# A change to a kernel

A Trainium2 kernel in Tile. Each change is traced through the code before it is run; then its result is given, and at the end why.

## The inputs

From the reference program:

~~~python
D_MODEL = 1024
BATCH = 1
SEQ = 512
DEPTH = 1
CHUNK = 64
QBLK = 128
N_MIXERS = 4
N_MEM = 256
ATT_HEADS = 16
ATT_HD = D_MODEL // ATT_HEADS
ML_HEADS = 4
ML_DK = D_MODEL // 2 // ML_HEADS
ML_DV = D_MODEL // ML_HEADS
GLA_HEADS = 4
GLA_DK = D_MODEL // 2 // GLA_HEADS
GLA_DV = D_MODEL // GLA_HEADS
GLA_RANK = 16
GLA_TAU = 16.0
XA_HEADS = 4
XA_HD = D_MODEL // XA_HEADS
D_FF = 2816
CONV_W = 3
DN_ALPHA = (2.0 * DEPTH) ** 0.25
DN_BETA = (8.0 * DEPTH) ** -0.25
LN_EPS = 1e-5
RMS_EPS = 1e-6
FOX_F_BIAS = 2.0
ML_F_BIAS = 3.0
SB_IN = 3 * D_MODEL
FOX_IN = 3 * D_MODEL + ATT_HEADS
ML_WIDTHS = [ML_HEADS * ML_DK, ML_HEADS * ML_DK, ML_HEADS * ML_DV, ML_HEADS * ML_DV, ML_HEADS, ML_HEADS]
GLA_WIDTHS = [GLA_HEADS * GLA_DK, GLA_HEADS * GLA_DK, GLA_HEADS * GLA_DV, GLA_HEADS * GLA_DV, GLA_RANK]
F32 = jnp.float32
DEPTH_2 = 2
N_A = DEPTH_2 // 2
N_B = DEPTH_2 - N_A
EPS = 1e-6
D_FF_2 = ((8 * D_MODEL + 3 * 256 - 1) // (3 * 256)) * 256
SSM_EXPAND = 2
CONV_W_2 = 4
def setup_inputs(seed=0):
    out = dict(first_inputs(seed))
    for name, value in second_inputs(seed + 1).items():
        if name != "x":
            out[name + "_2"] = value
    return out
def setup_inputs(seed=0):
    import zlib
    import numpy as np
    out = dict(_drawn_inputs(seed))
    spreads = {}
    factors = {'ffn_conv_b': 3.667, 'cmp_pos_k_2': 7.18}
    for name, (base, spread) in spreads.items():
        noise = np.random.default_rng([zlib.crc32(name.encode()), seed]).standard_normal(out[name].shape)
        drawn = base * np.exp(spread * noise) if base else spread * noise
        out[name] = __import__('jax').numpy.asarray(drawn.astype(out[name].dtype))
    for name, factor in factors.items():
        out[name] = (out[name] * factor).astype(out[name].dtype)
    return out
~~~

## The kernel

This version passes the check below. Parts that the changes do not touch are left out, as marked.

~~~python
import math
from contextlib import ExitStack
import numpy as np
import concourse.bass as bass
import concourse.tile as tile
from concourse import mybir
from concourse.masks import make_identity
from concourse._compat import with_exitstack
F32 = mybir.dt.float32
FR = mybir.dt.float32r
BF = mybir.dt.bfloat16
AF = mybir.ActivationFunctionType
ALU = mybir.AluOpType
AX = mybir.AxisListType
P = 128
T = 512
D = 1024
NT = 4
NK = 8
ALPHA = 2.0 ** 0.25
LN_EPS = 1e-5
RMS_EPS = 1e-6
NEG = -1e30
STAG = 5
NL = 4
NRAW, NWH = 4, 6
FFN_GROUPS = (6, 8, 8)
NFF = 22
MOD_ORDER = (0, 1, 2, 3, 4, 5, 12, 13, 6, 7, 8, 9, 10, 11)
COLS = {}
def _col_layout():
    at = 0
    for name, n in (("ln_g", 24), ("ln_b", 24), ("ffn_conv", 132), ("ffn_conv_b", 44),
                    ("npre_mix", 16), ("npre_ffn", 16), ("npost_mix", 16), ("npost_ffn", 16),
                    ("kv_norm", 8), ("mod_b", 96), ("kv_mod_b", 16),
                    ("ssm_conv", 96), ("ssm_conv_b", 24), ("ssm_norm", 16), ("ssm_d", 16)):
        COLS[name] = (at, n)
        at += n
    return at
NCOLS = _col_layout()
class Stream:
    def __init__(self, nc, pool, plan, raw_bufs, hl_bufs, ahead):
        self.nc, self.pool, self.plan = nc, pool, plan
        self.rb, self.hb, self.ahead = raw_bufs, hl_bufs, ahead
        self.at = 0
        self.n_dma = 0
        self.n_split = 0
        self.raw = {}
        self.hl = {}
        self.hook = None
    def _dma(self, i):
        name, ap, w = self.plan[i]
        t = self.pool.tile([P, 1024], F32, name=f"raw{i}", tag="raw", bufs=NRAW)
        self.nc.sync.dma_start(t[:, :w], ap)
        self.raw[i] = t
    def _split(self, i):
        w = self.plan[i][2]
        t = self.raw.pop(i)
        h = self.pool.tile([P, 1024], FR, name=f"wh{i}", tag="wh", bufs=self.hb)
        l = self.pool.tile([P, 1024], FR, name=f"wl{i}", tag="wl", bufs=self.hb)
        self.nc.scalar.copy(h[:, :w], t[:, :w])
        self.nc.vector.tensor_sub(l[:, :w], t[:, :w], h[:, :w].bitcast(F32))
        self.hl[i] = (h, l)
    def fill(self, upto):
        upto = min(upto, len(self.plan) - 1)
        while self.n_split <= upto:
            while self.n_dma <= self.n_split:
                self._dma(self.n_dma)
                self.n_dma += 1
            self._split(self.n_split)
            self.n_split += 1
    def group(self, names, aheads):
        at = self.at
        return [self.take(n, a, at) for n, a in zip(names, aheads)]
    def take(self, name, ahead=None, oldest=None):
        i = self.at
        assert self.plan[i][0] == name, (self.plan[i][0], name)
        self.fill(i + (self.ahead if ahead is None else ahead))
        self.at += 1
        oldest = i if oldest is None else oldest
        while self.n_dma < min(self.n_split + self.rb, len(self.plan)):
            self._dma(self.n_dma)
            self.n_dma += 1
        if self.hook and i == oldest:
            self.hook(i)
        return self.hl.pop(i)
def run_gens(*gens):
    live = [[g, float(next(g)), 0.0] for g in gens]
    stuck = set()
    while live:
# ... lines 91 to 99 left out
        if c is None:
            stuck.add(id(e))
        else:
            e[2] += c
            stuck.clear()
def rev(ap, lo, hi):
    a = ap[:, hi - 1:hi]
    return bass.AP(tensor=a.tensor, offset=a.offset, ap=[list(a.ap[0]), [-1, hi - lo]])
@with_exitstack
def kernel_body(ctx: ExitStack, tc: tile.TileContext, ins, out, dbg=None):
# ... lines 110 to 112 left out
    V, S, G = nc.vector, nc.scalar, nc.gpsimd
    cp = ctx.enter_context(tc.tile_pool(name="cp", bufs=1))
    wp = ctx.enter_context(tc.tile_pool(name="wp", bufs=1))
    bp = ctx.enter_context(tc.tile_pool(name="bp", bufs=1))
    sp = ctx.enter_context(tc.tile_pool(name="sp", bufs=4))
    pp = ctx.enter_context(tc.tile_pool(name="pp", bufs=8, space=bass.MemoryType.PSUM))
    ctx.enter_context(tc.manual_schedule())
    NG, NS = 17, 16
    uid = [0]
    def nm(s):
        uid[0] += 1
        return f"{s}_{uid[0]}"
    def gt(shape=(P, 1024), dt=F32, name="g"):
        return bp.tile(list(shape), dt, name=nm(name), tag="g", bufs=NG)
    def st(shape=(P, 512), dt=F32, name="s"):
        return bp.tile(list(shape), dt, name=nm(name), tag="s", bufs=NS)
    def bank(name="b"):
        return pp.tile([P, 512], F32, name=nm(name), tag="b", bufs=8)
    def small(w, name, bufs=3):
        return sp.tile([P, w], F32, name=nm(name), tag=name, bufs=bufs)
    def xt_pair():
        h = bp.tile([P, NK, T], FR, name=nm("xTh"), tag="xTh", bufs=1)
        l = bp.tile([P, NK, T], FR, name=nm("xTl"), tag="xTl", bufs=1)
        return h, l
    def f(ap):
        return ap.bitcast(F32)
    ident = cp.tile([P, P], F32, name="ident")
    make_identity(nc, ident)
    identb = cp.tile([P, P], BF, name="identb")
    V.tensor_copy(identb, ident)
    sbmask = cp.tile([P, P], BF, name="sbmask")
# ... lines 144 to 146 left out
    mhalf = cp.tile([P, 1], F32, name="mhalf")
    G.memset(mhalf, -0.5)
    onesr = cp.tile([P, P], FR, name="onesr")
# ... lines 150 to 153 left out
    dtb = cp.tile([32, 2], F32, name="dtb")
    nc.scalar.dma_start(dtb, ins["dtp"])
    sel = cp.tile([64, 32], F32, name="sel")
    nc.scalar.dma_start(sel, ins["sel"])
    cmaskb = cp.tile([P, P], BF, name="cmaskb")
# ... lines 159 to 161 left out
    cols = cp.tile([P, NCOLS], F32, name="cols")
    nc.scalar.dma_start(cols, ins["cols"])
    def col(name, i, n=1):
        at = COLS[name][0] + i
        return cols[:, at:at + n]
    plan = []
    def add(name, key, w=1024):
        ap = ins[key]
        return [(name, ap[i], w) for i in range(ap.shape[0])]
# ... lines 171 to 176 left out
    plan += add("xaq", "w_xaq") + add("mv", "w_mv") + add("xao", "w_xao")
    def plan_ffn(up, down, tag):
        u, d = add(tag + "u", up), add(tag + "d", down)
        j0 = 0
        for n in FFN_GROUPS:
            for j in range(j0, j0 + n):
                plan.extend([u[j], u[NFF + j]])
            for h in range(2):
                plan.extend(d[h * 11 + j0 // 2: h * 11 + (j0 + n) // 2])
            j0 += n
    plan_ffn("w_f1u", "w_f1d", "f1")
    w_ssm = {k: add("ssm" + k, "w_ssm" + k, 256 if k == "dt" else 1024) for k in ("dt", "z", "x", "B", "C")}
    plan += [w_ssm["B"][0], w_ssm["dt"][0], w_ssm["C"][0]] + w_ssm["x"][:4]
    for g in range(4):
        plan += w_ssm["z"][4 * g:4 * g + 4]
# ... lines 192 to 196 left out
    plan += add("wkv", "w_kv") + add("cmp", "w_cmp") + nsaq[:4] + add("nsag", "w_nsag", 384) + nsaq[4:]
    plan += add("nsao", "w_nsao")
    plan_ffn("w_f3u", "w_f3d", "f3")
    ws = Stream(nc, wp, plan, NRAW, NWH, 2)
    def mm3(o, lh, ll, rh, rl, start, stop):
        mm(o, lh, rl, start=start, stop=False)
        mm(o, lh, rh, start=False, stop=False)
        mm(o, ll, rh, start=False, stop=stop)
    def split(psrc, h, l, scale=None):
        if scale is None:
            S.copy(h, psrc)
            V.tensor_sub(l, psrc, f(h))
        else:
            S.mul(h, psrc, scale)
            V.scalar_tensor_tensor(l, psrc, scale, f(h), ALU.mult, ALU.subtract)
    def ws_unit(b, u, x, c0, c1):
        h, l = u
        for k in range(NK):
            sl = slice(k * P, (k + 1) * P)
            mm3(b[:, c0:c1], h[:, sl], l[:, sl], x[0][:, k, c0:c1], x[1][:, k, c0:c1],
                k == 0, k == NK - 1)
    def staggered(names, unit, evac, rest):
        us = ws.group(names, [0] * len(names))
        bs = [bank() for _ in us]
        rest = list(rest)
        for q in range(len(us) + 1):
            while rest and rest[0][0] <= q:
                rest.pop(0)[1]()
                if not rest:
                    ws.fill(ws.at + 1)
            if q < len(us):
                unit[q](us[q], bs[q], (0, 256))
        for q, (u, b) in enumerate(zip(us, bs)):
            unit[q](u, b, (256, 512))
            evac(q, b)
            yield 5.2 if q else 10.4
    def ws_stage(name, n, x, evac, stag=0, tail=None):
        yield n * 5.2
        if stag:
            yield from staggered([name] * stag, [lambda u, b, c: ws_unit(b, u, x, *c)] * stag, evac, tail)
        for q in range(stag, n):
            u = ws.take(name)
            b = bank()
            ws_unit(b, u, x, 0, 512)
            evac(q, b)
            yield 5.2
    def drive(gen):
        for _ in gen:
            pass
    def ts_mm(b, u, kk, kt, t, start, stop):
        h, l = u
        sl = slice(t * P, (t + 1) * P)
        mm3(b, kt[0][:, sl], kt[1][:, sl], h[:, kk * 512:(kk + 1) * 512],
            l[:, kk * 512:(kk + 1) * 512], start, stop)
    def run_stages(stages, t):
        for lag, what in stages:
            if 0 <= t - lag < NT:
                what(t - lag)
    def tails(stages, *places):
        return [(q, lambda t=NT + i: run_stages(stages, t)) for i, q in enumerate(places)]
    def down(name, kts, half0, half1, stages=(), last=True, final=False, nl=NL):
        n = len(kts) // 2
        yield n * 10.4
        nl = min(nl, 2 * n) if last else 0
        units = [(hf, u) for hf in range(2) for u in range(n)]
        bs = [None, None]
        def one(hf, u, w, t):
            for kk in range(2):
                ts_mm(bs[hf][t], w, kk, kts[2 * u + kk], t, u == 0 and kk == 0, u == n - 1 and kk == 1)
        for hf, u in units[:2 * n - nl]:
            if u == 0:
                bs[hf] = [bank() for _ in range(NT)]
            while kts[2 * u] is None or kts[2 * u + 1] is None:
                yield None
            w = ws.take(name)
            for t in range(NT):
                one(hf, u, w, t)
                if u == 0 and hf:
                    half0(t, bs[0][t])
                if t % 2:
                    yield 2.6
        rest = units[2 * n - nl:]
        while any(k is None for k in kts):
            yield None
        if nl:
            wl = ws.group([name] * nl, [0] * (nl - 1) + [NWH - nl])
            for hf in range(2):
                bs[hf] = bs[hf] or [bank() for _ in range(NT)]
        early = 0
        for t in range(NT):
            for (hf, u), w in zip(rest, wl if nl else ()):
                one(hf, u, w, t)
                if nl > n and (hf, u) == (0, n - 1):
                    half0(t, bs[0][t])
            if nl == n:
                while early < (NT if final else t + 1):
                    half0(early, bs[0][early])
                    early += 1
            late = stages
            if last and t == NT - 1:
                late = [s for s in stages if s[0] < 2]
                run_stages([s for s in stages if s[0] > 1], t)
                ws.fill(ws.at + 2)
            half1(t, bs[1][t])
            run_stages(late, t)
            if nl:
                yield 1.3 * nl
    def to_xT(src, t, x, ga, gb):
        sl = slice(t * P, (t + 1) * P)
        x32 = gt((P, NK, P), name="x32")
        bs = [bank() for _ in range(2)]
        for k in range(NK):
            nc.tensor.transpose(bs[k // 4][:, k % 4 * P:(k % 4 + 1) * P], src[:, k * P:(k + 1) * P], ident)
        for i in range(4):
            S.activation(x32[:, i, :], bs[0][:, i * P:(i + 1) * P], AF.Identity, bias=gb(i), scale=ga(i))
        for i in range(4):
            V.tensor_scalar(x32[:, 4 + i, :], bs[1][:, i * P:(i + 1) * P], ga(4 + i), gb(4 + i), ALU.mult, ALU.add)
        for q in range(2):
            ks = slice(4 * q, 4 * q + 4)
            S.copy(x[0][:, ks, sl], x32[:, ks, :])
            V.tensor_sub(x[1][:, ks, sl], x32[:, ks, :], f(x[0][:, ks, sl]))
    def rstd(var, eps, name="rs"):
        ve = small(1, "ve")
        V.tensor_scalar(ve, var, eps, None, ALU.add)
        r = small(1, name)
        G.tensor_tensor(r, ve, mhalf, ALU.pow)
        return r
    def rstd_sum(ss):
        ve = small(1, "ve")
        V.tensor_scalar(ve, ss, 1.0 / D, RMS_EPS, ALU.mult, ALU.add)
        r = small(1, "rs")
        G.tensor_tensor(r, ve, mhalf, ALU.pow)
        return r
    h = [None] * NT
    hsp = tc.dram_tile([T, D], F32, name="hsp")
    modc = cp.tile([P, 112], F32, name="modc")
    modp = [None]
    crow = cp.tile([P, D], F32, name="crow")
    class Mods:
        def __init__(self):
            self.order = [(8 * i + j, k) for i in MOD_ORDER for j in range(8) for k in range(2)]
            self.at, self.loaded, self.limit = 0, 0, 0
            self.raw = []
        def start(self):
            src = ins["c"]
            nc.scalar.dma_start(crow, bass.AP(tensor=src.tensor, offset=src.offset, ap=[[0, P], [1, D]]))
        def _load(self, upto):
            while self.loaded < min(upto, len(self.order)):
                r = st(name="mraw")
                nc.scalar.dma_start(r, ins["w_mod"][self.order[self.loaded]])
                self.raw.append(r)
                self.loaded += 1
        def step(self, n=1):
            for _ in range(n):
                self._step()
        def _step(self):
# ... lines 353 to 364 left out
            if self.at % 16 == 1:
                modp[0] = sp.tile([P, 8, 2], F32, name=nm("modp"), tag="modp", bufs=2)
# ... lines 367 to 369 left out
            if self.at % 16 == 0:
                i -= 7
                bias = col("mod_b", i, 8) if i < 96 else col("kv_mod_b", i - 96, 8)
                m = modc[:, i:i + 8]
                V.tensor_add(m, modp[0][:, :, 0], modp[0][:, :, 1])
                V.tensor_add(m, m, bias)
        def until(self, idx):
            self.limit = (MOD_ORDER.index(idx) + 1) * 16
        def finish(self):
            while self.at < self.limit:
                self._step()
    mods = Mods()
    def diag_prep(cl, n):
        gh = sp.tile([P, n], FR, name=nm("gh"), tag="gh", bufs=2)
        gl = small(n, "gl", bufs=2)
        V.tensor_copy(gh, cl)
        V.tensor_sub(gl, cl, f(gh))
        ds = []
        for src in (f(gh), gl):
            d = st((P, n, P), FR, name="dg")
            V.tensor_tensor(d, ident.unsqueeze(1).to_broadcast([P, n, P]),
                            src.unsqueeze(2).to_broadcast([P, n, P]), ALU.mult)
            ds.append(d)
        return ds
    def diag_rows(ds):
        b = bank()
        for q, d in enumerate(ds):
            mm(b, onesr, d.rearrange("p a b -> p (a b)"), start=q == 0, stop=q == 1)
        return b
    def gate_row(gate, npost):
        name, idx = npost
        gc = small(8, "gc", bufs=2)
        V.tensor_mul(gc, modc[:, gate * 8:gate * 8 + 8], col(name, idx * 8, 8))
        gp = gt(name="gp")
        for hf in range(2):
            ds = diag_prep(gc[:, hf * 4:hf * 4 + 4], 4)
            yield gp
            S.copy(gp[:, hf * 512:(hf + 1) * 512], diag_rows(ds))
        yield gp
    rows = {}
    def row(key, i):
        t = gt(name="row")
        src = ins[key]
        nc.scalar.dma_start(t, bass.AP(tensor=src.tensor, offset=src.offset + i * D, ap=[[0, P], [1, D]]))
        return t
    stats = {}
    def ln_half(t, b, hf):
        sl = slice(hf * 512, (hf + 1) * 512)
        V.scalar_tensor_tensor(h[t][:, sl], h[t][:, sl], ALPHA, b, ALU.mult, ALU.add)
        if hf == 0:
            stats[t] = small(12, "bst", bufs=5)
        V.bn_stats(stats[t][:, hf * 6:(hf + 1) * 6], h[t][:, sl])
    def ln_stat(t):
        mv = small(2, "mv")
        V.bn_aggr(mv, stats.pop(t))
        stats[t] = mv, rstd(mv[:, 1:2], LN_EPS)
    def ln_norm(t, cut=512):
        mv, r = stats.pop(t)
        xh = gt(name="xh")
        nmr = small(1, "nmr")
        V.scalar_tensor_tensor(nmr, mv[:, 0:1], -1.0, r, ALU.mult, ALU.mult)
        S.activation(xh[:, :cut], h[t][:, :cut], AF.Identity, bias=nmr, scale=r)
        if cut < D:
            V.tensor_scalar(xh[:, cut:], h[t][:, cut:], mv[:, 0:1], r, ALU.subtract, ALU.mult)
        return xh
    x = xt_pair()
    for q in range(4):
        r = wp.tile([P, 1024], F32, name=f"xraw{q}", tag="raw", bufs=NRAW)
# ... lines 438 to 465 left out
    SB_GRP = ((0, 1), (2,), (3,))
# ... lines 467 to 546 left out
    def mem_dma(eng):
        for q in range(2):
            r = gt((P, 4, 256), name="memraw")
            eng.dma_start(r, ins["memT"][:, 4 * q:4 * q + 4, :])
            memraw.append(r)
    def mem_split():
        memT.clear()
        for r in memraw:
            mh, ml = gt((P, 4, 256), FR, name="mh"), gt((P, 4, 256), FR, name="ml")
            S.copy(mh, r)
            V.tensor_sub(ml, r, f(mh))
            memT.append((mh, ml))
        memraw.clear()
# ... lines 560 to 594 left out
    def residual(t, src, grow, brow):
        G.tensor_tensor(h[t], src, grow, ALU.mult)
        G.tensor_tensor(h[t], h[t], brow, ALU.add)
    def ln_stage(name, kts, idx):
        rows, state = [], {"x": None}
        def half1(t, b):
            if t == 0:
                rows.extend([row("ln_g", idx), row("ln_b", idx)])
            ln_half(t, b, 1)
            ln_stat(t)
        def norm(t):
            xh[t] = ln_norm(t)
        def after(t):
            if state["x"] is None:
                state["x"] = xt_pair()
            to_xT(xh[t], t, state["x"], lambda k: col("ln_g", idx * 8 + k), lambda k: col("ln_b", idx * 8 + k))
            residual(t, xh.pop(t), *rows)
            if idx == 0:
                if "ln0" in dbg:
                    nc.sync.dma_start(dbg["ln0"][t * P:(t + 1) * P, :], h[t])
                G.dma_start(hsp[t * P:(t + 1) * P, :], h[t])
                h[t] = None
        stages = [(1, after), (0, norm)]
        return down(name, kts, lambda t, b: ln_half(t, b, 0), half1, stages), state, tails(stages, 2)
    def load_h(src):
        for t in range(NT):
            h[t] = gt(name="h")
            nc.scalar.dma_start(h[t], src[t * P:(t + 1) * P, :])
# ... lines 623 to 625 left out
        ws.hook = (lambda i: mods.step(2)) if it < 8 else None
# ... lines 627 to 647 left out
        for _, go in tail:
# ... lines 649 to 651 left out
    def xa_evac(i, b):
        o = gt((P, 2, T), FR, name="xq")
        split(b, o[:, 0, :], o[:, 1, :], scale=1.0 / 16.0)
        qT[i] = o
# ... lines 656 to 660 left out
        def trans(t, p):
            for hh in range(2):
                for m in range(2):
                    nc.tensor.transpose(tb[2 * hh + m][:, t * P:(t + 1) * P],
                                        p[:, hh, m * P:(m + 1) * P], ident)
# ... lines 666 to 695 left out
    def xa_out(hp):
        yield 5.2
        for hh in range(2):
            for dk in range(2):
                i = 4 * hp + 2 * hh + dk
                b = bank()
                for m in range(2):
                    cs = slice(i * P, (i + 1) * P)
                    mm3(b, vm[m][0][:, cs], vm[m][1][:, cs], pxT[hp, 2 * hh + m][:, 0, :],
                        pxT[hp, 2 * hh + m][:, 1, :], m == 0, m == 1)
                o = gt((P, 2, T), FR, name="xo")
                split(b, o[:, 0, :], o[:, 1, :])
                att[i] = (o[:, 0, :], o[:, 1, :])
                yield 1.3
    def seq(*gens):
        gens = list(gens)
        tot = [next(g) for g in gens]
        yield sum(tot)
        for g in gens:
            yield from g
    def q_part(n, **kw):
        base = [0]
        return ws_stage("xaq", n, x, None, **kw)
    mem_dma(G)
    drive(ws_stage("xaq", 4, x, xa_evac, stag=4, tail=tail))
    mem_split()
    run_gens(ws_stage("xaq", 4, x, lambda i, b: xa_evac(4 + i, b)), xa_scores(0))
# ... lines 723 to 730 left out
        for _, go in tail:
# ... lines 732 to 735 left out
    mods.until(5)
    ws.hook = lambda i: mods.step(2)
    def conv3(b, i):
        c = st(name="c3")
        S.activation(c, b, AF.Identity, bias=col("ffn_conv_b", i), scale=col("ffn_conv", 2 * 44 + i))
        if behind:
            behind.pop(0)()
        V.scalar_tensor_tensor(c[:, 1:], b[:, :T - 1], col("ffn_conv", 44 + i), c[:, 1:], ALU.mult, ALU.add)
        V.scalar_tensor_tensor(c[:, 2:], b[:, :T - 2], col("ffn_conv", i), c[:, 2:], ALU.mult, ALU.add)
        return c
    def ffn(tag, act, tail, amid=()):
        amid = list(amid)
        j0 = 0
        for gi, n in enumerate(FFN_GROUPS):
            held = {}
            kk = []
            def evac(i, b, j0=j0, kk=kk, held=held, gi=gi):
                j = j0 + i // 2
                o = act(j, i % 2, b, held)
                if o is not None:
                    kk.append(o)
                    if gi == 2 and amid:
                        amid.pop(0)()
            drive(ws_stage(tag + "u", 2 * n, x, evac, stag=STAG if gi == 0 else 0, tail=tail))
            yield gi, kk
            j0 += n
    behind = []
    def act1(j, which, b, held):
# ... lines 764 to 768 left out
        g = held.pop(0)
        o = gt((P, 2, T), FR, name="pT")
        def gate():
            V.tensor_mul(c, c, g)
            split(c, o[:, 0, :], o[:, 1, :])
        behind.append(gate)
        return (o[:, 0, :], o[:, 1, :])
    for gi, kk in ffn("f1", act1, tail):
        while behind:
            behind.pop(0)()
        if gi < 2:
            def part(t, b, hf, gi=gi):
                sl = slice(hf * 512, (hf + 1) * 512)
                if gi == 0:
                    V.scalar_tensor_tensor(h[t][:, sl], h[t][:, sl], ALPHA, b, ALU.mult, ALU.add)
                else:
                    V.tensor_add(h[t][:, sl], h[t][:, sl], b)
            drive(down("f1d", kk, lambda t, b: part(t, b, 0), lambda t, b: part(t, b, 1), last=False))
    last_k = kk
    grow, brow = row("ln_g", 2), row("ln_b", 2)
    def half2(t, b, hf):
        sl = slice(hf * 512, (hf + 1) * 512)
        V.tensor_add(h[t][:, sl], h[t][:, sl], b)
        if hf == 0:
            stats[t] = small(12, "bst", bufs=5)
        V.bn_stats(stats[t][:, hf * 6:(hf + 1) * 6], h[t][:, sl])
    def half2b(t, b):
        half2(t, b, 1)
        ln_stat(t)
    rr = {}
    def rms_a(t):
        xh[t] = gt(name="xh")
        ss = small(1, "ss")
        S.activation(xh[t], h[t], AF.Square, accum_out=ss)
        rr[t] = ss
    def rms_b(t):
        rr[t] = rstd_sum(rr[t])
    def rms_c(t):
        r = rr.pop(t)
        S.mul(xh[t][:, :512], h[t][:, :512], r)
        V.tensor_scalar(xh[t][:, 512:], h[t][:, 512:], r, None, ALU.mult)
    def spill(t):
        nc.scalar.dma_start(hsp[t * P:(t + 1) * P, :], h[t])
        h[t] = None
    def norm2(t):
        z = ln_norm(t)
        for eng, sl in ((G, slice(640, 1024)), (V, slice(0, 640))):
            eng.tensor_tensor(h[t][:, sl], z[:, sl], grow[:, sl], ALU.mult)
            eng.tensor_tensor(h[t][:, sl], h[t][:, sl], brow[:, sl], ALU.add)
        rms_a(t)
    def norm2c(t):
        rms_c(t)
        if "ln2" in dbg:
            nc.sync.dma_start(dbg["ln2"][t * P:(t + 1) * P, :], h[t])
        spill(t)
    state = {"x": None}
    def ada(sc, sh, gname, gidx):
        a = small(8, "adaA", bufs=3)
        V.scalar_tensor_tensor(a, modc[:, sc * 8:sc * 8 + 8], 1.0, col(gname, gidx * 8, 8), ALU.add, ALU.mult)
        return (lambda k: a[:, k:k + 1]), (lambda k: modc[:, sh * 8 + k:sh * 8 + k + 1])
    ws.hook = None
    mods.finish()
    aA, aB = ada(1, 0, "npre_mix", 0)
    def after2(t):
        if state["x"] is None:
            state["x"] = xt_pair()
        to_xT(xh.pop(t), t, state["x"], aA, aB)
    acsr = st((72, T), FR, name="acsr")
    chk = st(name="chk")
    nc.scalar.dma_start(chk[64:72], ins["chunk"])
    G.tensor_copy(acsr[64:72, :], chk[64:72])
    stages = [(1, rms_b), (2, after2), (1, norm2c), (0, norm2)]
    drive(down("f1d", last_k, lambda t, b: half2(t, b, 0), half2b, stages))
    tail = tails(stages, 1, 4)
    x = state["x"]
    if "ln2" in dbg:
        return
    dcols = st((P, 3, NT, 32), name="dcols")
    dtc, tlc, dec = (dcols[:, q] for q in range(3))
    acsd = tc.dram_tile([64, T], F32, name="acsd")
    dts = {}
    def dt_steps():
        yield 1.0
        r = slice(0, 32)
        b = dts.pop("b")
        xb, u, w, dt_, d = (st(name=n) for n in ("dx", "du", "dw", "dt", "dd"))
        S.activation(xb[r], b[r], AF.Identity, bias=dtb[:, 0:1])
        S.activation(u[r], xb[r], AF.Abs)
        S.activation(u[r], u[r], AF.Exp, scale=-1.0)
        an = small(1, "an", 1)
        S.activation(an[r], dtb[:, 1:2], AF.Exp)
        V.tensor_scalar(w[r], u[r], 1.0, None, ALU.add)
        yield 0.1
        S.activation(dt_[r], w[r], AF.Ln)
        V.scalar_tensor_tensor(d[r], w[r], 1.0, u[r], ALU.subtract, ALU.subtract)
        V.reciprocal(w[r], w[r])
        V.tensor_mul(d[r], d[r], w[r])
        V.tensor_sub(dt_[r], dt_[r], d[r])
        V.scalar_tensor_tensor(dt_[r], xb[r], 0.0, dt_[r], ALU.max, ALU.add)
        yield 0.1
        acs, tl = u, d
        V.tensor_scalar(w[r], dt_[r], an[r], -1.0, ALU.mult, ALU.mult)
        el = small(4, "el", 1)
# ... lines 872 to 892 left out
        b3 = bank()
        mm(b3[:, :P], onesf[:32, :], dg[r, :P], start=True, stop=True)
        V.tensor_copy(dec, b3[:, :P].rearrange("p (c j) -> p c j", c=NT))
        yield 0.7
    def conv4(b, i, c):
        S.activation(c, b, AF.Identity, bias=col("ssm_conv_b", i), scale=col("ssm_conv", 72 + i))
        for k in range(1, 4):
            V.scalar_tensor_tensor(c[:, k:], b[:, :T - k], col("ssm_conv", (3 - k) * 24 + i), c[:, k:],
                                   ALU.mult, ALU.add)
        silu()
        raw_c.append(c)
    raw_c = []
    def silu():
        if raw_c:
            c = raw_c.pop()
            S.activation(c, c, AF.Silu)
    xs, Bn, Cn, yst, sz = {}, {}, {}, {}, {}
    def in_evac(kind, i, b):
        if kind == "dt":
            dts["b"] = b
        elif kind == "B":
# ... lines 914 to 918 left out
        elif kind == "z":
            sz[i] = st(name="sz")
            S.activation(sz[i], b, AF.Silu)
            silu()
        else:
            if i % 2 == 0:
                xs[i // 2] = gt((P, 2, T), name="xs")
            conv4(b, i, xs[i // 2][:, i % 2, :])
    def in_unit(u, b, c0, c1, m=P):
        for k in range(NK):
            sl = slice(k * m, (k + 1) * m)
            mm3(b[:m, c0:c1], u[0][:, sl], u[1][:, sl], x[0][:, k, c0:c1], x[1][:, k, c0:c1], k == 0, k == NK - 1)
    def in_dense(seq_):
        yield 5.2 * len(seq_)
        for kind, i in seq_:
            u = ws.take("ssm" + kind)
            b = bank()
            in_unit(u, b, 0, T)
            in_evac(kind, i, b)
            yield 5.2
    class Group:
        def __init__(self, g):
            self.g, self.hs = g, slice(g * 8, g * 8 + 8)
            self.S, self.xt, self.m, self.eb = [], {}, {}, {}
        def P(self):
            g, hs = self.g, self.hs
            self.selh = selh = gt((72, 8, P), FR, name="selh")
            S.copy(selh[0:64], sel[:, hs].unsqueeze(2).to_broadcast([64, 8, P]))
            for q in range(2):
# ... lines 948 to 957 left out
            for c in range(NT):
                cs = slice(c * P, (c + 1) * P)
                mm(b[:, cs], Bn[g][:, cs], Cn[g][:, cs], start=True, stop=True)
            Bn.pop(g)
            S.copy(self.CB, b)
            self.sel2 = st((64, 8, 64), FR, name="sel2")
            S.copy(self.sel2, sel[:, hs].unsqueeze(2).to_broadcast([64, 8, 64]))
            self.xdt = []
# ... lines 966 to 981 left out
        def St(self, c):
            b = bank()
            mm(b, self.B[:, c * P:(c + 1) * P], self.xt.pop(c), start=True, stop=True)
            s = st(name="S")
            if c == 0:
                S.copy(s, b)
            else:
                V.tensor_tensor(s.rearrange("p (j e) -> p j e", j=8),
                                self.S[-1].rearrange("p (j e) -> p j e", j=8),
                                dec[:, c, self.hs].unsqueeze(2).to_broadcast([P, 8, 64]), ALU.mult)
                V.tensor_add(s, s, b)
            self.S.append(s)
        def A(self, j):
# ... lines 995 to 1001 left out
            b = bank()
            mm(b, self.sel2[:, 2 * j:2 * j + 2, :].rearrange("p a b -> p (a b)"), acsr[0:64, :], start=True, stop=True)
            eb = self.eb[j] = st(name="eb")
            S.activation(eb, b, AF.Exp)
            V.tensor_tensor(m, m, self.CB.unsqueeze(1).to_broadcast([P, 2, T]), ALU.mult)
        def Y(self, j):
# ... lines 1008 to 1011 left out
            for hh in range(2):
                for c in range(NT):
                    cs = slice(c * P, (c + 1) * P)
                    mm(yb[hh * 64:hh * 64 + 64, cs], self.xdt[c][:, j * P + hh * 64:j * P + hh * 64 + 64],
                       m[:, hh, cs], start=True, stop=True)
            for c in range(1, NT):
                cs = slice(c * P, (c + 1) * P)
                mm(ib[:, cs], self.S[c - 1][:, j * P:(j + 1) * P], Cn[g][:, cs], start=True, stop=True)
            if j % 2 == 0:
                yst[jj // 2] = gt((P, 2, T), name="y")
# ... lines 1022 to 1026 left out
            if j == 0:
                self.sq = st(name="sacc")
                S.activation(self.sq, y, AF.Square)
            else:
                S.activation(eb, y, AF.Square)
                G.tensor_tensor(self.sq, self.sq, eb, ALU.add)
            if j == 3:
                Cn.pop(g)
        def F(self):
            b = bank()
            for c in range(NT):
                mm(b[:, c:c + 1], self.sq[:, c * P:(c + 1) * P], onesf[:, 0:1], start=True, stop=True)
            gr, self.rg = small(4, "gr"), small(4, "rg")
            V.tensor_scalar(gr, b[:, 0:4], 1.0 / 512.0, RMS_EPS, ALU.mult, ALU.add)
            G.tensor_tensor(self.rg, gr, mhalf.to_broadcast([P, 4]), ALU.pow)
        def N0(self):
            self.ds = diag_prep(self.rg, 4)
        def N(self):
            rb = diag_rows(self.ds)
            for j in range(4):
                jj = 4 * self.g + j
                y = yst[jj // 2][:, j % 2, :]
                V.scalar_tensor_tensor(y, y, col("ssm_norm", jj), rb, ALU.mult, ALU.mult)
            xs.pop(2 * self.g), xs.pop(2 * self.g + 1)
    first = [("B", 0), ("dt", 0), ("C", 0), ("x", 0)]
    dtg = dt_steps()
    def first_evac(q, b):
        in_evac(*first[q], b)
        if q == 1:
            next(dtg)
            next(dtg)
    drive(staggered(["ssm" + k for k, _ in first],
                    [lambda u, b, c, m=32 if k == "dt" else P: in_unit(u, b, *c, m) for k, _ in first],
                    first_evac, tail))
    for i in range(1, 4):
        drive(in_dense([("x", i)]))
        if i < 3:
            next(dtg)
    kts = [None] * 16
    def keep(i):
        y = yst[i // 2][:, i % 2, :]
        if i < 8:
            hi, lo = xy[0][:, i, :], xy[1][:, i, :]
        else:
            o = gt((P, 2, T), FR, name="yT")
            hi, lo = o[:, 0, :], o[:, 1, :]
        S.copy(hi, y)
        V.tensor_sub(lo, y, f(hi))
        kts[i] = (hi, lo)
        if i % 2:
            yst.pop(i // 2)
    def dense_units(g):
        z = [("z", 4 * g + j) for j in range(4)]
        if g < 3:
            return z + [("B", g + 1), ("C", g + 1)] + [("x", 4 * g + 4 + j) for j in range(4)]
        return z
    Gr = [Group(g) for g in range(4)]
    def scan_steps(g):
        q = Gr[g]
        return [
            [q.P] + ([lambda: next(dtg)] if g == 0 else []),
            [lambda: q.X(0), lambda: q.X(1)],
            [lambda: q.X(2), lambda: q.St(0), lambda: q.A(0)],
# ... lines 1090 to 1097 left out
    def post_stage(name, kts, gp, ypart, ab, final=None, done=None):
        yg, s0, r1 = {}, {}, {}
        state = {"x": None}
        def half(t, b, hf):
            sl = slice(hf * 512, (hf + 1) * 512)
            if ypart is None:
                y, src = st(name="yg"), b
            else:
                y = src = ypart[t, hf]
                V.tensor_add(y, y, b)
            ss = small(1, "ss0", bufs=10)
            j = st(name="junk")
            S.activation(j, src, AF.Square, accum_out=ss)
            V.tensor_mul(y, src, gp[:, sl])
            yg[t, hf], s0[t, hf] = y, ss
        def half1(t, b):
            half(t, b, 1)
            ss = small(1, "ss")
            V.tensor_tensor(ss, s0.pop((t, 0)), s0.pop((t, 1)), ALU.add)
            r1[t] = rstd_sum(ss)
        def add(t):
            r = r1.pop(t)
            for hf in range(2):
                sl = slice(hf * 512, (hf + 1) * 512)
                V.scalar_tensor_tensor(h[t][:, sl], yg.pop((t, hf)), r, h[t][:, sl], ALU.mult, ALU.add)
            if final is None:
                rms_a(t)
            else:
                final(t)
        def scale(t):
            rms_c(t)
            if done is not None:
                done(t)
        def turn(t):
            if callable(ab):
                ab(t, xh.pop(t))
                return
            if state["x"] is None:
                state["x"] = xt_pair()
            to_xT(xh.pop(t), t, state["x"], *ab)
        stages = [(0, add)] if final else [(1, rms_b), (2, turn), (1, scale), (0, add)]
        return (down(name, kts, lambda t, b: half(t, b, 0), half1, stages, final=bool(final)), state,
                tails(stages, 1, 4))
    gpg, gps = gate_row(2, ("npost_mix", 0)), []
    for g in range(4):
        steps = scan_steps(g)
        if g:
            q = Gr[g - 1]
            steps[1] = [q.F] + steps[1]
            steps[2] = [q.N0] + steps[2]
            steps[3] = [q.N] + steps[3]
        if g == 3:
            steps[0] += [lambda: next(gpg)]
            steps[1] += [lambda: next(gpg)]
            steps[2] += [lambda: gps.append(next(gpg))]
        for u, todo in zip(dense_units(g), steps):
            drive(in_dense([u]))
            for go in todo:
                go()
    xy = xt_pair()
    gen, pst, tail = post_stage("ssmo", kts, gps[0], None, ada(4, 3, "npre_ffn", 0))
    next(gen)
    q = Gr[3]
    for i in range(4):
        keep(i)
    rest = [steps[4], steps[5], steps[6], steps[7], steps[8], [q.F, q.N0], [q.N]]
    for u in range(6):
        for i in (2 * u + 4, 2 * u + 5):
            if i < 12:
                keep(i)
        for _ in range(2):
            next(gen)
# ... lines 1170 to 1173 left out
    mods.until(11)
    ws.hook = lambda i: mods.step(2)
    for i in range(12, 16):
        keep(i)
    for t in range(NT):
        h[t] = gt(name="h")
        G.dma_start(h[t], hsp[t * P:(t + 1) * P, :])
    drive(gen)
    x = pst["x"]
    kts = None
    if "xm0" in dbg:
        for _, go in tail:
# ... lines 1186 to 1189 left out
    def act2(j, which, b, held):
        if which == 0:
            c = st(name="sa")
            S.activation(c, b, AF.Silu)
            held[0] = c
            return None
        c = held.pop(0)
        V.tensor_mul(c, c, b)
        o = gt((P, 2, T), FR, name="pT")
        split(c, o[:, 0, :], o[:, 1, :])
        return (o[:, 0, :], o[:, 1, :])
    def ffn2(tag, gate, npost, tail, ab, final=None, done=None):
        yp, rows = {}, gate_row(gate, npost)
        gps = []
        for gi, kk in ffn(tag, act2, tail, [lambda: gps.append(next(rows))] * 3):
            if gi == 2:
                break
            def part(t, b, hf, gi=gi):
                if gi == 0:
                    yp[t, hf] = st(name="yp")
                    S.copy(yp[t, hf], b)
                else:
                    V.tensor_add(yp[t, hf], yp[t, hf], b)
            drive(down(tag + "d", kk, lambda t, b: part(t, b, 0), lambda t, b: part(t, b, 1), last=False))
        gen, pst, rest = post_stage(tag + "d", kk, gps[0], yp, ab, final, done)
        drive(gen)
        return pst["x"], rest
    xr = [None] * NT
    def to_raw(src, t):
        xr[t] = gt((P, NK, P), name="xr")
        for q in range(2):
            b = bank()
            for i in range(4):
                k = 4 * q + i
                nc.tensor.transpose(b[:, i * P:(i + 1) * P], src[:, k * P:(k + 1) * P], ident)
            S.copy(xr[t][:, 4 * q:4 * q + 4, :], b.rearrange("p (k t) -> p k t", k=4))
    def affine(t, dst, tmp, ga, gb):
        sl = slice(t * P, (t + 1) * P)
        for k in range(NK):
            if k % 4 < 2:
                S.activation(tmp[:, k, :], xr[t][:, k, :], AF.Identity, bias=gb(k), scale=ga(k))
            else:
                V.tensor_scalar(tmp[:, k, :], xr[t][:, k, :], ga(k), gb(k), ALU.mult, ALU.add)
            if k % 4 == 3:
                ks = slice(k - 3, k + 1)
                S.copy(dst[0][:, ks, sl], tmp[:, ks, :])
                V.tensor_sub(dst[1][:, ks, sl], tmp[:, ks, :], f(dst[0][:, ks, sl]))
    state = {"x": None}
    def kv_after(t, src):
        if state["x"] is None:
            state["x"] = xt_pair()
            state["ab"] = ada(13, 12, "kv_norm", 0)
        to_raw(src, t)
        tmp = gt((P, NK, P), name="x32")
        affine(t, state["x"], tmp, *state["ab"])
    def spill0(t):
        if "xf0" in dbg:
            nc.sync.dma_start(dbg["xf0"][t * P:(t + 1) * P, :], h[t])
        spill(t)
    _, tail = ffn2("f2", 5, ("npost_ffn", 0), tail, kv_after, done=spill0)
    x = state["x"]
    ws.hook = None
    mods.finish()
    if "xf0" in dbg:
        return
    pe = cp.tile([P, 2, 2, 8], F32, name="pe")
# ... lines 1256 to 1260 left out
    camask = cp.tile([P, P], BF, name="camask")
# ... lines 1262 to 1264 left out
    cpmask = cp.tile([P, NT, 32], BF, name="cpmask")
# ... lines 1266 to 1287 left out
    wl, at0 = [], ws.at
# ... lines 1289 to 1301 left out
    wl = None
# ... lines 1303 to 1320 left out
    XX = {}
# ... lines 1322 to 1348 left out
    def rotary(v, n, t):
        c = rope[:, t, 0].unsqueeze(1).to_broadcast([P, n, 16])
        sn = rope[:, t, 1]
        ta = st((P, n, 16), name="ta")
        G.tensor_tensor(ta[:, :, 0:8], v[:, :, 8:16], sn[:, 0:8].unsqueeze(1).to_broadcast([P, n, 8]), ALU.mult)
        G.tensor_tensor(ta[:, :, 8:16], v[:, :, 0:8], sn[:, 8:16].unsqueeze(1).to_broadcast([P, n, 8]), ALU.mult)
        G.tensor_tensor(v[:, :, 0:16], v[:, :, 0:16], c, ALU.mult)
        G.tensor_tensor(v[:, :, 0:16], v[:, :, 0:16], ta, ALU.add)
# ... lines 1357 to 1359 left out
    KB = st((P, 2, 64), name="KB")
    G.memset(KB, 0.0)
    VB = st((P, 2, P), FR, name="VB")
# ... lines 1363 to 1382 left out
    def compress2(ty):
        b = bank()
        for q in range(2):
            nc.tensor.transpose(b[:, q * P:(q + 1) * P], hsd[ty][:, q], ident)
        hT[ty] = st((P, 2, P), name="hT")
        S.copy(hT[ty].rearrange("p a b -> p (a b)"), b[:, :256])
# ... lines 1389 to 1427 left out
    def gates_mm():
        w = ws.take("nsag")
        b = bank()
        in_unit(w, b, 0, T, 48)
        sg = st(name="sg")
        S.activation(sg[0:48], b[0:48], AF.Sigmoid)
        gb[0] = sg
    def gates_tr():
        sg = gb.pop(0)
        b = bank()
        for t in range(NT):
            nc.tensor.transpose(b[:, t * 48:(t + 1) * 48], sg[0:48, t * P:(t + 1) * P], ident[:48, :48])
        V.tensor_copy(gts, b[:, :192].rearrange("p (t j) -> p t j", t=NT))
# ... lines 1441 to 1444 left out
        def turn(t):
            b = bank()
            for pr in range(4):
                nc.tensor.transpose(b[:, pr * P:(pr + 1) * P],
                                    qt[t][:, hf * 512 + pr * P:hf * 512 + (pr + 1) * P], ident)
            qc[t] = st(name="qc")
            S.copy(qc[t], b)
            rotary(qt[t][:, hs].rearrange("p (e d) -> p e d", e=8), 8, t)
# ... lines 1453 to 1464 left out
    def cmp_scores(hf, t):
        tp, i = t // 2, t % 2
        if i == 0:
            cs_[hf, tp] = bank("cs")
            mm(cs_[hf, tp].rearrange("p (t e c) -> p t e c", t=2, e=8), identb,
               cpmask[:, 2 * tp:2 * tp + 2].unsqueeze(2).to_broadcast([P, 2, 8, 32]), start=True, stop=False)
        b, q = cs_[hf, tp], qc.pop(t)
        for pr in range(4):
            at = i * 256 + pr * 64
            mm(b[:, at:at + 64], q[:, pr * P:(pr + 1) * P], KB[:, hf], start=False, stop=i == 1 and pr == 3)
    def cmp_soft_a(hf, tp):
        b = cs_.pop((hf, tp)).rearrange("p (e c) -> p e c", e=16)
        p = pc[hf, tp] = st((P, 16, 32), name="pc")
        mx = small(16, "cmx", 2)
        V.tensor_reduce(mx, b, AX.X, ALU.max)
        V.tensor_scalar(mx, mx, -1e20, None, ALU.max)
        V.tensor_tensor(p, b, mx.unsqueeze(2).to_broadcast([P, 16, 32]), ALU.subtract)
    def cmp_exp(hf, tp):
        S.activation(pc[hf, tp], pc[hf, tp], AF.Exp)
    def cmp_soft_b(hf, tp):
        p = pc[hf, tp]
        sm = small(16, "csm", 2)
        V.tensor_reduce(sm, p, AX.X, ALU.add)
        V.tensor_scalar(sm, sm, 1e-30, None, ALU.max)
        V.reciprocal(sm, sm)
        g3 = gts[:, 2 * tp:2 * tp + 2, 24 * hf:24 * hf + 24].rearrange("p t (e b) -> p t e b", b=3)[:, :, :, 0]
        V.tensor_tensor(sm.rearrange("p (t e) -> p t e", t=2), sm.rearrange("p (t e) -> p t e", t=2), g3, ALU.mult)
        G.tensor_tensor(p, p, sm.unsqueeze(2).to_broadcast([P, 16, 32]), ALU.mult)
# ... lines 1493 to 1505 left out
    def spare(q, name):
        return wp.tile([P, 2, T], FR, name=nm(name), tag=("wh", "wl", "raw")[q], bufs=(NWH, NWH, NRAW)[q])
    Qs, sc, pt, nx, px, ob = {}, {}, {}, {}, {}, {}
    kts = [None] * 8
# ... lines 1510 to 1524 left out
    A_GRP = ((3,), (0, 2), (1,))
    def at_s(it, q):
        pr, hh, br = it
        K = Kx[br, 2 * (pr // 4) + hh]
        qs = Qs[pr][:, hh]
        b = sbank[q]
        at = 0
# ... lines 1532 to 1539 left out
    def at_m(it, q):
        if q == 0:
            nx[it] = small(4, "amx", 4)
        at = 0
        for i in A_GRP[q]:
            w = (i + 1) * P
            V.tensor_reduce(nx[it][:, i:i + 1], sbank[q][:, at:at + w], AX.X, ALU.max, negate=True)
            at += w
    def at_x(it, q):
        if q == 0:
            px[it] = {}, small(4, "asm", 4), gt(name="p")
        tiles, sm, big = px[it]
        p = big[:, q * 512:(q + 1) * 512] if q < 2 else st((P, 256), name="p")
        at = 0
        for i in A_GRP[q]:
            w = (i + 1) * P
            S.activation(p[:, at:at + w], sbank[q][:, at:at + w], AF.Exp, bias=nx[it][:, i:i + 1],
                         accum_out=sm[:, i:i + 1])
            tiles[i] = p[:, at:at + w]
            at += w
    def at_g(it):
        pr, hh, br = it
        sm = px[it][1]
        V.reciprocal(sm, sm)
        V.tensor_tensor(sm, sm, gts[:, :, 3 * (2 * pr + hh) + 1 + br], ALU.mult)
    def at_r(it):
        tiles, sm, _ = px[it]
        for i in (3, 1) if it[0] > 1 else (1,):
            G.tensor_scalar(tiles[i], tiles[i], sm[:, i:i + 1], None, ALU.mult)
    def at_r2(it):
        tiles, sm, _ = px[it]
        V.tensor_scalar(tiles[2], tiles[2], sm[:, 2:3], None, ALU.mult)
    def at_r0(it):
        tiles, sm, _ = px[it]
        for i in (0,) if it[0] > 1 else (0, 3):
            S.mul(tiles[i], tiles[i], sm[:, i:i + 1])
    T_GRP = ((0,), (1,), (2, 3))
    def at_t(it, q):
        tiles, b, at = px[it][0], tbank[q], 0
        for s_ in T_GRP[q]:
            for i in range(s_, NT):
                nc.tensor.transpose(b[:, at + (i - s_) * P:at + (i - s_ + 1) * P],
                                    tiles[i][:, s_ * P:(s_ + 1) * P], ident)
            at += (NT - s_) * P
        if q == 0:
            pt[it] = []
        if q == 2:
            px.pop(it)
        pt[it].append((b, at))
    def at_l(it):
        banks, pt[it] = pt[it], {}
        for q, (grp, (b, at)) in enumerate(zip(T_GRP, banks)):
            o = spare(q, "pT")
            split(b[:, :at], o[:, 0, :at], o[:, 1, :at])
            at = 0
            for s_ in grp:
                w = (NT - s_) * P
                pt[it][s_] = o[:, 0, at:at + w], o[:, 1, at:at + w]
                at += w
# ... lines 1599 to 1613 left out
    def at_c(it):
        pr, hh, br = it
        if br:
            o = ob.pop((pr, hh))
            if hh == 0:
                ob[pr] = st(name="o32")
            tmp = st(name="oc")
            S.copy(tmp[0:64], o[64:128])
            V.tensor_add(ob[pr][hh * 64:hh * 64 + 64], o[0:64], tmp[0:64])
    def at_o(it):
        pr, hh, br = it
        if hh and br:
            o, k = ob.pop(pr), gt((P, 2, T), FR, name="oT")
            if pr < 7:
                G.tensor_copy(k[:, 0, :], o)
                G.tensor_sub(k[:, 1, :], o, f(k[:, 0, :]))
            else:
                split(o, k[:, 0, :], k[:, 1, :])
            kts[pr] = (k[:, 0, :], k[:, 1, :])
    def probs(it):
        for q in range(len(A_GRP)):
            at_s(it, q)
            at_m(it, q)
        for q in range(len(A_GRP)):
            at_x(it, q)
        at_g(it)
        at_r(it)
    def first_scores():
        sbank.extend(bank("sc") for _ in A_GRP)
        probs(items[0])
        at_r0(items[0])
        at_r2(items[0])
    def whole(gen, *a):
        return lambda: drive(gen(*a))
# ... lines 1648 to 1654 left out
    ws.rb = 1
# ... lines 1656 to 1670 left out
    gen, gp8, nsao = None, gate_row(8, ("npost_mix", 1)), []
    def nsao_start():
        nsao.extend(post_stage("nsao", kts, gp, None, ada(10, 9, "npre_ffn", 1)))
        next(nsao[0])
    tbank = [bank("tp") for _ in T_GRP]
    for n in range(-1, len(items)):
        def at(k, what, *a):
            if 0 <= n + k < len(items):
                what(items[n + k], *a)
# ... lines 1680 to 1720 left out
    ws.rb = NRAW
# ... lines 1722 to 1727 left out
    kts = None
    if "xm1" in dbg:
        for _, go in tail:
# ... lines 1731 to 1734 left out
    def store(t):
        nc.sync.dma_start(out[t * P:(t + 1) * P, :], h[t])
    ffn2("f3", 11, ("npost_ffn", 1), tail, None, final=store)
def _ws(w):
    k, m = w.shape
    return w.reshape(k // P, P, m // P, P).transpose(2, 1, 0, 3).reshape(m // P, P, k // P * P)
def _ts(w):
    k, n = w.shape
    return w.reshape(k // 256, 2, P, n // 512, 512).transpose(3, 0, 2, 1, 4).reshape(-1, P, 1024)
def _cols(a):
    return np.ascontiguousarray(a, dtype=np.float32).reshape(-1, P).T
def layout(i):
# ... lines 1747 to 1780 left out
    half = 8
# ... lines 1782 to 1790 left out
    a["chunk"] = np.tile(-np.repeat(np.eye(NT, dtype=np.float32), P, axis=1), (2, 1))
    a["sel"] = np.tile(np.eye(32, dtype=np.float32), (2, 1))
# ... lines 1793 to 1804 left out
def kernel(**inputs):
# ... lines 1806 to 1811 left out
    for name, a in arrays.items():
        feed[f"in_{name}_dram"] = a
        ins[name] = nc.dram_tensor(f"in_{name}_dram", a.shape, mybir.dt.from_np(a.dtype), kind="ExternalInput").ap()
    out = nc.dram_tensor("out_0_dram", (T, D), F32, kind="ExternalOutput").ap()
# ... lines 1816 to 1820 left out
~~~

## The check

Each version is built for the chip and then run in the instruction-level simulator with its race detector on. The run must end, and the outputs must be finite and agree with the reference within bounds. A version can fail by a data race, a semaphore race, a deadlock, NaN or inf, wrong values, a read of memory that it has not written, or a refusal by the build. The simulator fills memory that was never written with NaN and refuses most reads of bytes that still belong to an earlier tile. Tile gives a tile its slot at its first write; tiles of one tag take their slots in the order in which the code first writes them, while other ready work may be reordered; a deadlock over slots is found when the kernel is built.

## Change 1, to the kernel above

~~~diff
--- before.py
+++ after.py
@@ -48,6 +48,7 @@
         self.raw = {}
         self.hl = {}
         self.hook = None
+        self.apart = {}
     def _dma(self, i):
         name, ap, w = self.plan[i]
         t = self.pool.tile([P, 1024], F32, name=f"raw{i}", tag="raw", bufs=NRAW)
@@ -56,6 +57,14 @@
     def _split(self, i):
         w = self.plan[i][2]
         t = self.raw.pop(i)
+        if i in self.apart:
+            h, l = [[self.apart[i]() for _ in range(2)] for _ in range(2)]
+            for k in range(2):
+                sl = slice(k * 512, (k + 1) * 512)
+                self.nc.scalar.copy(h[k], t[:, sl])
+                self.nc.vector.tensor_sub(l[k], t[:, sl], h[k].bitcast(F32))
+            self.hl[i] = (h, l)
+            return
         h = self.pool.tile([P, 1024], FR, name=f"wh{i}", tag="wh", bufs=self.hb)
         l = self.pool.tile([P, 1024], FR, name=f"wl{i}", tag="wl", bufs=self.hb)
         self.nc.scalar.copy(h[:, :w], t[:, :w])
@@ -246,15 +255,15 @@
     def ts_mm(b, u, kk, kt, t, start, stop):
         h, l = u
         sl = slice(t * P, (t + 1) * P)
-        mm3(b, kt[0][:, sl], kt[1][:, sl], h[:, kk * 512:(kk + 1) * 512],
-            l[:, kk * 512:(kk + 1) * 512], start, stop)
+        h, l = [p[kk] if isinstance(p, list) else p[:, kk * 512:(kk + 1) * 512] for p in (h, l)]
+        mm3(b, kt[0][:, sl], kt[1][:, sl], h, l, start, stop)
     def run_stages(stages, t):
         for lag, what in stages:
             if 0 <= t - lag < NT:
                 what(t - lag)
     def tails(stages, *places):
         return [(q, lambda t=NT + i: run_stages(stages, t)) for i, q in enumerate(places)]
-    def down(name, kts, half0, half1, stages=(), last=True, final=False, nl=NL):
+    def down(name, kts, half0, half1, stages=(), last=True, final=False, nl=NL, apart=0):
         n = len(kts) // 2
         yield n * 10.4
         nl = min(nl, 2 * n) if last else 0
@@ -279,7 +288,9 @@
         while any(k is None for k in kts):
             yield None
         if nl:
-            wl = ws.group([name] * nl, [0] * (nl - 1) + [NWH - nl])
+            for i in range(apart):
+                ws.apart[ws.at + nl - 1 - i] = lambda: st(dt=FR, name="wx")
+            wl = ws.group([name] * nl, [0] * (nl - 1) + [NWH - nl + apart])
             for hf in range(2):
                 bs[hf] = bs[hf] or [bank() for _ in range(NT)]
         early = 0
@@ -838,7 +849,7 @@
     nc.scalar.dma_start(chk[64:72], ins["chunk"])
     G.tensor_copy(acsr[64:72, :], chk[64:72])
     stages = [(1, rms_b), (2, after2), (1, norm2c), (0, norm2)]
-    drive(down("f1d", last_k, lambda t, b: half2(t, b, 0), half2b, stages))
+    drive(down("f1d", last_k, lambda t, b: half2(t, b, 0), half2b, stages, nl=6, apart=1))
     tail = tails(stages, 1, 4)
     x = state["x"]
     if "ln2" in dbg:
@@ -1136,7 +1147,8 @@
                 state["x"] = xt_pair()
             to_xT(xh.pop(t), t, state["x"], *ab)
         stages = [(0, add)] if final else [(1, rms_b), (2, turn), (1, scale), (0, add)]
-        return (down(name, kts, lambda t, b: half(t, b, 0), half1, stages, final=bool(final)), state,
+        return (down(name, kts, lambda t, b: half(t, b, 0), half1, stages, final=bool(final),
+                     **(dict(nl=5, apart=1) if name=="nsao" else {})), state,
                 tails(stages, 1, 4))
     gpg, gps = gate_row(2, ("npost_mix", 0)), []
     for g in range(4):
~~~

### Trace

1. The diff, hunk by hunk.
   - `Stream.__init__`: a dict `apart`, empty.
   - `_split`: for an index in `apart`, h and l become lists of two half tiles, each from a callable, filled by two ScalarE copies and two VectorE subtractions; tags `wh`/`wl` are not used.
   - `ts_mm`: picks `p[kk]` for a list, else the old 512-column slice.
   - `down`: parameter `apart=0`; before the group it registers `ws.at + nl - 1 - i` with `st(dt=FR, name="wx")` (tag `s`, 16 slots); the last ahead grows by `apart`.
   - Last `f1d`: nl 4 becomes 6, apart 1.
   - `post_stage`: `nsao` gets nl 5, apart 1; `ssmo`, `f2d`, `f3d` keep theirs.

2. Shapes and operands in `_split`. The nested comprehension makes four tiles of (128, 512) in FR, 2048 bytes per partition, the same as the F32 default of `st`. `sl` is 0:512 then 512:1024. Do the units have all 1024 columns? `f1d` and `nsao` come from `add(...)` with w=1024, and `_ts` reshapes to 1024. Columns kk*512 to (kk+1)*512 of raw therefore become `h[kk]`, exactly what `ts_mm` then takes. The copy to FR rounds, and the subtraction reads the rounded value through `bitcast(F32)`, as `f(gh)` does on a whole tile in `diag_prep`. All operands are in SBUF on ScalarE and VectorE, starting at partition 0. The matmul gets 512 fp32 output columns, one bank. No objection here.

3. Python scope. `self` and `i` inside the nested comprehension close over the method. The lambda in `down` captures only `st`. `_split` sets `self.hl[i]` before returning, so `take` can pop it; `fill` increments `n_split` after the call either way. `p[kk]` in `ts_mm` binds before h and l are reassigned. Closed.

4. Could the registered unit already have been split, so that `apart` is ignored and `wh` holds one unit too many? For `f1d`: the last FFN group has 8 kts, n=4, 8 units at base..base+7. With nl=6, `units[:2]` are taken first with ahead 2: fill(base+2), fill(base+3). `n_split` is then base+4. The preceding `f1u` take reached only base+1. The group starts with `ws.at`=base+2 and registers base+2+5=base+7. It is unsplit, so the branch runs.

   For `nsao`: 8 kts, n=4, nl=5, `units[:3]` reach fill(base+4); the group begins at base+3 and registers base+7. Lines around 1648-1720 are left out; on the printed takes, base+7 is unsplit.

5. `wh`/`wl` slots, six each. `f1d` group: base+2..base+6 are ordinary (5), base+7 is apart, and the last take has ahead 6-6+1=1, so fill(base+8) splits `ssmB` into a sixth. First writes: base..base+5 fill six slots; base+6 and base+8 reuse those of base and base+1, whose matmuls all precede in phase one. At t=3 `ws.fill(ws.at + 2)` asks for base+9 and base+10; these are emitted after the t=3 matmuls, the last readers of the group. No cycle.

   `nsao`: base+3..base+6 (4) plus ahead 6-5+1=2, units base+8 and base+9, makes six. The third unit, base+10, comes at t=3 after the matmuls. The `spare` tiles on these tags belong to attention, which step 8 shows finished.

6. Raw slots: `_dma` stays at most `rb` units ahead of `n_split`, and the apart raw tile is released after its second subtraction. `t = self.raw.pop(i)` is unchanged. Closed.

7. `s` slots for `wx` in `f1d`. Before the drive, `acsr` and `chk` are written; `chk` ends at the GpSimd copy. The c3 tiles end with `behind` drained. `mods.finish()` ran and the hook is None; `_step` is partly left out, so the number of `mraw` tiles loaded ahead is not visible. Can four `wx` be refused a slot? Soon afterwards `dt_steps` holds dx, du, dw, dt and dd beside `acsr`, six live tiles, with the hook still None, so any preloaded `mraw` are held then too. `wx` plus `acsr` is five. The last `wx` reader is the t=3 matmul, ahead of those dt tiles in code. There is room.

8. `s` slots in `nsao`. The group is reached only after `while any(k is None for k in kts): yield None`, so `at_o` has set every entry, and the o banks were read through `at_c`. Attention's `s` tiles have their last accesses earlier in code. During the t loop: four `wx`, two `yg`, two `junk`, eight in all; `add` at lag 0 releases `yg` every t. Sixteen slots suffice on what is printed.

9. Coverage of units and `half0`. nl=6: rest is (0,2),(0,3),(1,0)..(1,3), six weights in the zip. For each t, `one` on (0,2) and (0,3) finishes `bs[0][t]`; stop falls at u=3, kk=1. Then `nl > n` and (0, n-1) calls `half0(t, bs[0][t])` once. The `nl == n` branch is skipped, and the early `u == 0 and hf` call never runs as both early units have hf=0. Is start set for half 1? (1,0) is in rest with u==0, kk==0, so yes. t=0, t=2 and t=3 behave alike. nl=5: rest is (0,3),(1,0)..(1,3); same branch. `half1` follows `half0` for each t, so `stats[t]` and `s0[t,0]` exist before they are used.

10. Banks. `bs[0]` holds four, opened in phase one; `bs[1][t]` is first written at t. At t=2 `to_xT` on tile 0 wants two: seven have been first written, so the eighth slot and `bs[0][0]`'s, read by `half0(0)`, serve. At t=3 `bs[1][3]` takes a slot released by earlier halves. Each half lies in its own bank, so a `first_mm` in one clears no bits of another: the Trainium skill's PSUM page bounds the cleared region to the output's bank. Matmul, then ScalarE and VectorE reads of one bank, are serialised by the framework's bank tracking. No open conflict.

11. Is the number of generator steps safe? The first `nsao` phase yields 6 times rather than 8. If left-out lines call `next` a fixed number of times after the kts are complete, the group could begin before h is reloaded. The loop and the following lines (1680-1727) are not printed; this is not settled and no fault follows from it.

12. Space: no pool tag gains a buffer or a larger shape, so SBUF and PSUM totals are unchanged.

13. Weighing. No printed line yields a race, a stale read or a wrong product. The riskiest new access is the four `wx` tiles in the shared `s` tag, read to the end of t=3; in `f1d` they need no more room than the later dt tiles beside `acsr`, and in `nsao` the `any(k is None ...)` gate puts attention behind them. The remainder of doubt is the unseen driving of `nsao` and its slot load. The forecast is that the version passes.

Verdict before the run: it passes the check (chance of passing: 85 in 100).

### Result

The version passed the check.

## Why change 1 passed

A near version deadlocked:

~~~text
DeadlockException: Deadlock detected!
Tile wh130_6607 (needed by I-6609, InstTensorCopy from kernel.py::65) is waiting for a slot of tag 'wh' of pool 'wp' (bufs=6); all of that tag's slots are held by wh124_6497, wh125_6535, wh126_6585, wh127_6591, wh128_6597, wh129_6603.
Tile raw134_6617 (needed by I-6618, InstDMACopy from kernel.py::55) is waiting for a slot of tag 'raw' of pool 'wp' (bufs=4); all of that tag's slots are held by raw130_6589, raw131_6595, raw132_6601, raw133_6615.
If the tiles on a line above must be live at the same time, raise bufs= for their tag or give some of them another tag.
  line 1822, in kernel: with _tile.TileContext(nc) as tc:
~~~

From that version to this one (the hunks that bear on the fault; 3 others are left out):

~~~diff
--- before.py
+++ after.py
@@ -25,5 +25,5 @@
 NL = 4
 NRAW, NWH = 4, 6
-FFN_GROUPS = (8, 8, 6)
+FFN_GROUPS = (6, 8, 8)
 NFF = 22
 MOD_ORDER = (0, 1, 2, 3, 4, 5, 12, 13, 6, 7, 8, 9, 10, 11)
@@ -285,5 +290,5 @@
         if nl:
             for i in range(apart):
-                ws.apart[ws.at + i] = lambda: gt(dt=FR, name="wx")
+                ws.apart[ws.at + nl - 1 - i] = lambda: st(dt=FR, name="wx")
             wl = ws.group([name] * nl, [0] * (nl - 1) + [NWH - nl + apart])
             for hf in range(2):
@@ -845,5 +850,5 @@
     G.tensor_copy(acsr[64:72, :], chk[64:72])
     stages = [(1, rms_b), (2, after2), (1, norm2c), (0, norm2)]
-    drive(down("f1d", last_k, lambda t, b: half2(t, b, 0), half2b, stages, nl=6, apart=2))
+    drive(down("f1d", last_k, lambda t, b: half2(t, b, 0), half2b, stages, nl=6, apart=1))
     tail = tails(stages, 1, 4)
     x = state["x"]
~~~

The change works only if the registered unit is still unsplit when the group begins, and only if the group's `wh` tiles plus the prefetch fit six slots. `ws.apart[ws.at + nl - 1 - i]` secures the first. In the last `f1d`, n=4 and nl=6, so two units are taken first and splitting has reached base+3. The group starts at base+2 and the registered unit is base+7. Then base+2 to base+6 and one prefetched unit, base+8, hold six `wh` slots until the t=3 matmuls. In `nsao`, four ordinary units and two prefetched ones also make six.

The near version registered `ws.at + i` with apart=2. Its last group had six down units and nl=6, so nothing was taken first, and the preceding `take` (ahead 2) had already split the first two units. Both registrations came too late, yet the last ahead was 6-6+2=2. The message agrees: wh124 to wh129, likely the whole group, hold all six slots, and wh130, the first prefetched unit, waits. Their t=3 readers come later in the code. raw134 then waits behind raw130 to raw133.

The deciding rule is the code's: `_split` tests `apart` only once per unit, and `wh` has six slots.

On a chip. No chip run of this version is shown, and a pass in the simulator leaves that open.

The trace in hindsight. Steps 4 and 5 decided it. Recounted: `f1d` has split up to base+3 and registers base+7, with five ordinary units plus base+8 in `wh`; `nsao` registers base+7 with four plus two. Six each, as written. Step 9's coverage and step 11's six early yields against eight also recount.

Step 7 on `_step`, step 8 on attention's remaining tiles, and step 11 on how `nsao` is driven rested on left-out lines. The pass settles their doubts for this build and simulator run: the `wx` tiles found slots in `s`, and the shorter first phase broke nothing.

To carry over. When a prefetched stream gets an alternative buffer by index, check that the index is still unsplit when it is registered. Then count the group's ordinary tiles plus the enlarged prefetch against the tag's slots up to the group's last reader.
